# A change to a kernel

A Trainium2 kernel in Tile for eight cores. Each change is traced through the code before it is run; then its result is given, and at the end why.

## The inputs

From the reference program:

~~~python
D_MODEL = 1024
BATCH = 1
SEQ = 1024
DEPTH = 2
D_MIX = D_MODEL
DN_HEADS = 4
DN_HEAD_DIM = 128
DN_WIDTH = DN_HEADS * DN_HEAD_DIM
DN_CONV = 4
CHUNK = 64
SC_WIDTH = D_MIX - DN_WIDTH
SC_GROUPS = 4
SC_GROUP_DIM = SC_WIDTH // SC_GROUPS
SC_CONV = 3
D_FF = ((8 * D_MODEL + 3 * 256 - 1) // (3 * 256)) * 256
W_IN_COLS = 4 * DN_WIDTH + 2 * DN_HEADS + 3 * SC_WIDTH
EPS = 1e-6
kernel_name = 'hybrid_gdn_shortconv_swiglu'
_drawn_inputs = setup_float32
def setup_float32(seed: int = 0) -> dict:
    key = jax.random.key(0)
    ks = jax.random.split(key, 16)
    f32 = jnp.float32
    def nrm(k, shape, scale):
        return jax.random.normal(k, shape, f32) * scale
    def gain(k, shape):
        return 1.0 + 0.02 * jax.random.normal(k, shape, f32)
    x = nrm(ks[0], (BATCH, SEQ, D_MODEL), 1.0)
    norm1_g = gain(ks[1], (DEPTH, D_MODEL))
    w_in = nrm(ks[2], (DEPTH, D_MODEL, W_IN_COLS), D_MODEL ** -0.5)
    dn_conv_w = nrm(ks[3], (DEPTH, DN_CONV, 3 * DN_WIDTH), DN_CONV ** -0.5)
    dn_a_log = jnp.log(jax.random.uniform(ks[4], (DEPTH, DN_HEADS), f32, 1.0, 16.0))
    dt = jnp.exp(jax.random.uniform(ks[5], (DEPTH, DN_HEADS), f32, math.log(1e-3), math.log(1e-1)))
    dn_dt_bias = dt + jnp.log(-jnp.expm1(-dt))
    dn_norm_g = gain(ks[6], (DEPTH, DN_HEAD_DIM))
    sc_conv_w = nrm(ks[7], (DEPTH, SC_CONV, SC_WIDTH), SC_CONV ** -0.5)
    sc_norm_g = gain(ks[8], (DEPTH, SC_WIDTH))
    w_out = nrm(ks[9], (DEPTH, D_MIX, D_MODEL), D_MIX ** -0.5)
    norm2_g = gain(ks[10], (DEPTH, D_MODEL))
    ffn_w_gate = nrm(ks[11], (DEPTH, D_MODEL, D_FF), D_MODEL ** -0.5)
    ffn_w_up = nrm(ks[12], (DEPTH, D_MODEL, D_FF), D_MODEL ** -0.5)
    ffn_w_down = nrm(ks[13], (DEPTH, D_FF, D_MODEL), D_FF ** -0.5)
    final_norm_g = gain(ks[14], (D_MODEL,))
    return {'x': x, 'norm1_g': norm1_g, 'w_in': w_in, 'dn_conv_w': dn_conv_w,
            'dn_a_log': dn_a_log, 'dn_dt_bias': dn_dt_bias, 'dn_norm_g': dn_norm_g,
            'sc_conv_w': sc_conv_w, 'sc_norm_g': sc_norm_g, 'w_out': w_out,
            'norm2_g': norm2_g, 'ffn_w_gate': ffn_w_gate, 'ffn_w_up': ffn_w_up,
            'ffn_w_down': ffn_w_down, 'final_norm_g': final_norm_g}
def setup_float32(seed=0):
    import zlib
    import numpy as np
    out = dict(_drawn_inputs(seed))
    spreads = {}
    factors = {'dn_norm_g': 5.197, 'sc_norm_g': 3.296, 'norm2_g': 3.07, 'final_norm_g': 2.871}
    for name, (base, spread) in spreads.items():
        noise = np.random.default_rng([zlib.crc32(name.encode()), seed]).standard_normal(out[name].shape)
        drawn = base * np.exp(spread * noise) if base else spread * noise
        out[name] = __import__('jax').numpy.asarray(drawn.astype(out[name].dtype))
    for name, factor in factors.items():
        out[name] = (out[name] * factor).astype(out[name].dtype)
    return out
def setup_inputs():
    return {k: jnp.asarray(v).astype(jnp.bfloat16) for k, v in setup_float32(0).items()}
~~~

## The kernel

This version passes the check below. Parts that the changes do not touch are left out, as marked.

~~~python
import contextlib
import math
import concourse.bass as bass
from concourse import mybir
from concourse.libnrt import PhysicalAddress, get_dma_mask_from_physical, logical_to_physical_core_id
G8 = [list(range(8))]
AF = mybir.ActivationFunctionType
ALU = mybir.AluOpType
F32 = mybir.dt.float32
BF = mybir.dt.bfloat16
EPS = 1e-6
ET = mybir.EngineType
def input_shard_spec():
    h4 = ("core_a", "core_b")
    a8 = ("core_a", "core_b", "hbm")
    return {
        "dn_a_log": (None, h4),
        "dn_dt_bias": (None, h4),
        "sc_conv_w": (None, None, h4),
        "sc_norm_g": (None, h4),
        "ffn_w_gate": (None, None, a8),
        "ffn_w_up": (None, None, a8),
        "ffn_w_down": (None, a8, None),
    }
T_K, T_Q, T_V, T_Z, T_GC, T_HV, T_GB = range(7)
FT = [(0, 128), (128, 128), (256, 96)]
def kernel(tc, ins, outs):
# ... lines 28 to 42 left out
    ):
        order.enter_context(tc.manual_schedule(engines={ET.PE, ET.Activation, ET.DVE, ET.Pool, ET.SP}))
        def ps(dtype=F32, cols=512, name="ps"):
            return pp.tile([128, cols], dtype, tag="ps", name=name)
        c_one = cp.tile([128, 1], F32, name="c_one")
        dve.memset(c_one[:], 1.0)
        warm = cp.tile([128, 1], F32, name="warm")
        x_bf = wp.tile([128, 1024], BF, name="x_bf", tag="xbf")
        parn = [cp.tile([128, 128], BF, name=f"parn{i}") for i in range(2)]
        dve.memset(parn[0][:], 0.0)
        dve.memset(parn[1][:], 0.0)
        par = cp.tile([128, 128], BF, name="par")
# ... lines 55 to 61 left out
        hs = cp.tile([128, 4], BF, name="hs")
        def load_params():
            h_pl = nc.gpsimd.partition_id() // 2
            pool.dma_start(out=par[0:24, :], in_=ins["dn_conv_w"][:, :, :].rearrange("l t (j w) -> (l t j) w", j=3)[:, bass.ds(h_pl * 128, 128)])
            pool.dma_start(out=par[24:30, :], in_=ins["sc_conv_w"][:, :, :].rearrange("l t c -> (l t) c"))
            pool.dma_start(out=par[30:32, :], in_=ins["dn_norm_g"][:, :])
            pool.dma_start(out=par[32:34, :], in_=ins["sc_norm_g"][:, :])
        offs = {T_K: 512, T_Q: 0, T_V: 1024, T_Z: 1536, T_GB: 2056, T_GC: 2568, T_HV: 3080}
        wab8 = [cp.tile([128, 8, 8], BF, name=f"wab8_{l}") for l in range(2)]
        def load_wab(l):
            nc.sync.dma_start(out=wab8[l][:], in_=ins["w_in"][l, :, 2048:2056].rearrange("(k p) c -> p k c", p=128))
        load_wab(0)
        def hold(t, src):
            if src is not None:
                nc.sync.dma_start(out=t, in_=src)
        def load_win(l, t, lo, hi):
            for i in range(lo, hi):
                nc.sync.dma_start(
                    out=t[:, :, i, :],
                    in_=ins["w_in"][l, :, bass.ds(h_sp * 128 + offs[i], 128)].rearrange("(k p) c -> p k c", p=128),
                )
        def win_tile(l):
            return cp.tile([128, 8, 7, 128], BF, name=f"win_{l}", tag="win")
        win = win_tile(0)
        load_win(0, win, 0, 3)
        def load_wout(l, after):
            t = cp.tile([128, 8, 1024], BF, name=f"wout_{l}", tag="wout")
            hold(t[0:1, 0, 0:1], after)
            nc.sync.dma_start(out=t[:], in_=ins["w_out"][l].rearrange("(k p) c -> p k c", p=128))
            return t
        def load_wgu(l, after):
            r = []
            for nm in ("gate", "up"):
                t = cp.tile([128, 8, 352], BF, name=f"w{nm}_{l}", tag="w" + nm)
                hold(t[0:1, 0, 0:1], after)
                nc.sync.dma_start(out=t[:], in_=ins["ffn_w_" + nm][l].rearrange("(k p) c -> p k c", p=128))
                r.append(t)
            return r
        def load_wd(l, after):
            t = cp.tile([128, 3, 1024], BF, name=f"wd_{l}", tag="wd")
            for m, (o, n) in enumerate(FT):
                hold(t[0:1, m, 0:1], after)
                nc.sync.dma_start(out=t[0:n, m, :], in_=ins["ffn_w_down"][l, o : o + n, :])
            return t
        def tri(name, op, base, cm, step, fill, on, dtype):
            t = cp.tile([128, 128], dtype, name=name)
            pool.memset(t[:], on)
            pool.affine_select(out=t[:], in_=t[:], pattern=[[step, 128]], compare_op=op, fill=fill,
                               base=base, channel_multiplier=cm)
            return t
        ident = tri("ident", ALU.is_equal, 0, 1, -1, 0.0, 1.0, BF)
        load_params()
        wab0 = [cp.tile([128, 8, 128], BF, name=f"wab_{l}") for l in range(2)]
        ones = cp.tile([128, 128], BF, name="ones")
        dve.memset(ones[:], 1.0)
        zeros = cp.tile([128, 512], BF, name="zeros")
        dve.memset(zeros[:], 0.0)
        onesm = cp.tile([128, 128], BF, name="onesm")
        dve.memset(onesm[:], 1.0 / 128)
        onese = cp.tile([128, 128], BF, name="onese")
        dve.memset(onese[:], EPS * 128)
        onef = cp.tile([128, 128], F32, name="onef")
        dve.memset(onef[:], 1.0)
        mhalf = cp.tile([128, 4], F32, name="mhalf")
        dve.memset(mhalf[:], -0.5)
        c_eps = cp.tile([128, 1], F32, name="c_eps")
        dve.memset(c_eps[:], EPS)
        c_oeps = cp.tile([128, 1], F32, name="c_oeps")
        dve.memset(c_oeps[:], EPS * 128 * EPS)
        par8 = cp.tile([128, 4, 2], F32, name="par8")
        dve.memset(par8[:, :, 0:1], 1.0)
        dve.memset(par8[:, :, 1:2], 0.0)
        first_half = cp.tile([128, 1], F32, name="first_half")
        dve.tensor_copy(first_half[:], par8[:].rearrange("p a b -> p (a b)")[:, bass.ds(pid_v, 1)])
        identF = cp.tile([128, 128], F32, name="identF")
        dve.tensor_copy(identF[:], ident[:])
        def per_g(shape, name):
            return [cp.tile(shape, BF, name=f"{name}{g}") for g in range(2)]
# ... lines 140 to 143 left out
        ysend = [cp.tile([128, 8, 8, 64], BF, name="ysend")] * 2
        yrecv = [cp.tile([128, 8, 8, 64], BF, name="yrecv")] * 2
        s_all = []
        for l in range(2):
            s_all.append(cp.tile([128, 9, 128], BF, name=f"s_all{l}"))
        osend = cp.tile([128, 2, 8, 64], BF, name="osend")
        orecv = cp.tile([128, 2, 8, 64], BF, name="orecv")
        for g in range(2):
            dve.memset(own8[g][:, :, :, 0:3], 0.0)
        def norm_sq(g):
            sq = rp.tile([128, 512], BF, name="sq", tag="sq")
            act.activation(sq[:], x[:, g].rearrange("p k t -> p (k t)"), AF.Square)
            return sq
        def norm_gain(g, col):
            xg = rp.tile([128, 8, 64], F32, name="xg", tag="xg")
            pool.tensor_tensor(xg[:], x[:, g], ncol[:, col : col + 8].unsqueeze(2).to_broadcast([128, 8, 64]), ALU.mult)
            return xg
        def norm_rows(sq):
            p = ps(cols=8, name="msc")
            for k in range(8):
                pe.matmul(p[0:64, 0:1], sq[:, 64 * k : 64 * k + 64], ones[:, 0:1], start=(k == 0), stop=(k == 7))
            m = rp.tile([64, 1], F32, name="ms", tag="ms")
            dve.tensor_scalar(m[:], p[0:64, 0:1], 1.0 / 1024, EPS, ALU.mult, ALU.add)
            return m
        def norm_dg(m):
            r = rp.tile([64, 1], F32, name="rstd", tag="rstd")
            pool.tensor_tensor(r[:], m[:], mhalf[0:64, 0:1], ALU.pow)
            dg = rp.tile([64, 64], F32, name="dg", tag="dg")
            dve.tensor_scalar_mul(dg[:], identF[0:64, 0:64], r[:])
            return dg
        def norm_bc(dg):
            rb = ps(cols=64, name="rb")
            pe.matmul(rb[:], onef[0:64, :], dg[:], start=True, stop=True)
            return lambda s: rb[:, 32 * s : 32 * s + 32]
        def norm_lnexp(sq):
            p = ps(cols=64, name="msb")
            for k in range(8):
                pe.matmul(p[:], ones[:], sq[:, 64 * k : 64 * k + 64], start=(k == 0), stop=(k == 7))
            r = rp.tile([128, 64], F32, name="nrs", tag="nrs")
            act.activation(r[:], p[:], AF.Abs_reciprocal_sqrt, scale=1.0 / 1024, bias=c_eps[:])
            return r[:]
        def bck(rb, lo, hi, n=8):
            return rb[:, lo:hi].unsqueeze(1).to_broadcast([128, n, hi - lo])
        def cpy(p, o, i):
            if p == 0:
                dve.tensor_copy(o, i)
            else:
                act.activation(o, i, AF.Copy)
        def prep_mix(g, xg, rb):
            ov = own8[g][:].rearrange("p (h s) k c -> p s h k c", s=2)
            for s in range(2):
                dve.tensor_tensor(ov[:, s, 0, :, 3:35], xg[:, :, 32 * s : 32 * s + 32], bck(rb(s), 0, 32), ALU.mult)
                if s and g:
                    dve.tensor_copy(ov[:, 1, 0, :, 0:3], ov[:, 0, 0, :, 32:35])
                act.activation(ov[:, s, 1], ov[:, s, 0], AF.Copy)
            for hh in range(2, 4):
                dve.tensor_copy(own8[g][:, 2 * hh : 2 * hh + 2], own8[g][:, 0:2])
        def a2a(cc, sem, dst, src, pat):
            inc = cc.remote_dma_broadcast_einops(dst, src, remote_sem=cc.sems[sem], rearrange=pat)
            cc.wait_inc(cc.sems[sem], inc, acquire=[dst])
        def send_own(cc, sem, g):
            a2a(cc, sem, hT1[g][:], own8[g][:], "R p S k f -> S p R k f")
        for l in range(2):
            dve.memset(wab0[l][:], 0.0)
        x = cp.tile([128, 2, 8, 64], F32, name="x")
        sq_t = wp.tile([128, 1024], BF, name="sq_t", tag="lg")
        ss = wp.tile([128, 1], F32, name="ss")
        act.activation(sq_t[:], x_bf[:], AF.Square, accum_out=ss[:])
        pcol = cp.tile([128, 34], F32, name="pcol")
        ncol = cp.tile([128, 40], F32, name="ncol")
# ... lines 214 to 217 left out
        rs0 = wp.tile([128, 1], F32, name="rs0")
# ... lines 219 to 225 left out
        def xT(i, g):
            return xTs[i][:].rearrange("p (k s g t) -> p k s g t", k=4, s=2, g=2)[:, :, :, g, :]
        def st(ap):
            return ap.rearrange("p k (s t) -> p k s t", s=2)
        def gain0(g):
            for i in range(2):
                dve.tensor_tensor(st(xg0s[g][:, 4 * i : 4 * i + 4]), xT(i, g),
                                  ncol[:, 4 * i : 4 * i + 4].unsqueeze(2).unsqueeze(3).to_broadcast([128, 4, 2, 32]), ALU.mult)
        def keep_warm0(n):
            p = ps(name="warmp")
            for i in range(n):
                pe.matmul(p[:], ones[:], zeros[:], start=True, stop=True)
        xg0s = [rp.tile([128, 8, 64], F32, name="xg", tag="xg") for g in range(2)]
        keep_warm0(2)
        gain0(0)
        dg0 = wp.tile([128, 128], F32, name="dg0")
# ... lines 242 to 262 left out
        def make_wab(l):
            t = wab0[l]
            for j in range(2):
                dve.tensor_copy(t[:, :, j : j + 1], wab8[l][:, :, bass.ds(h_v + 4 * j, 1)])
            wab.append(t)
        for l in range(2):
            diag.append(cp.tile([128, 15, 128], BF, name=f"diag_{l}"))
        def make_diag(l, lo=0, hi=15):
            for j in range(lo, hi):
                col = 12 * l + 3 * (j % 4) + (1, 0, 2)[j // 4] if j < 12 else 24 + 3 * l + j - 12
                dve.tensor_scalar(diag[l][:, j, :], ident[:], pcol[:, col : col + 1], 0.5 if j < 12 else 1.0, ALU.mult, ALU.mult)
        make_wab(0)
        dve.tensor_copy(pcol[:], parT2[:, 0:34])
        parT3 = ps(BF, 128, "parT3")
        pe.transpose(parT3[:], parn[1][:], ident[:])
        dve.tensor_copy(ncol[:, 16:40], parT3[:, 16:40])
        hsf = cp.tile([128, 4], F32, name="hsf")
        dve.tensor_copy(hsf[:], hs[:])
        nega = cp.tile([128, 2], F32, name="nega")
        act.preload_act_table_set("exp_and_others")
        act.activation(nega[:], hsf[:, 0:2], AF.Exp)
        dve.tensor_scalar_mul(nega[:], nega[:], -1.0)
        halfg = cp.tile([128, 2], F32, name="halfg")
        dve.tensor_scalar_mul(halfg[:], pcol[:, 30:32], 0.5)
        make_diag(0, 0, 4)
        Uf = tri("Uf", ALU.is_ge, 0, -1, 1, 0.0, 1.0, F32)
        SLf = tri("SLf", ALU.is_gt, 0, 1, -1, 0.0, 1.0, F32)
        SLb = tri("SLb", ALU.is_gt, 0, 1, -1, 0.0, 1.0, BF)
        for l in range(2):
            pool.memset(s_all[l][:, 0:1, :], 0.0)
        bdm = cp.tile([128, 128], BF, name="bdm")
        obm = cp.tile([128, 128], BF, name="obm")
        def make_masks():
            dve.memset(bdm[:], 0.0)
            for b in range(4):
                sl = slice(32 * b, 32 * b + 32)
                dve.memset(bdm[sl, sl], 1.0)
            dve.tensor_tensor(bdm[:], bdm[:], SLb[:], ALU.mult)
            dve.tensor_tensor(obm[:], SLb[:], bdm[:], ALU.subtract)
        def cs(c):
            return slice(128 * c, 128 * c + 128)
        def bcm(t, n):
            return t[:].unsqueeze(1).to_broadcast([128, n, 128])
        def c4(ap, n=4):
            return ap.rearrange("p (a b) -> p a b", a=n)
        class Mixer:
            def __init__(self, l, W):
                self.l, self.W = l, W
                self.bufs = {i: wp.tile([128, 515], BF, name=f"pb{i}", tag=f"pb{i}") for i in (T_K, T_Q, T_V, T_GC)}
                self.cv = wp.tile([128, 515], BF, name="cv", tag="cv")
                self.gbt = wp.tile([128, 512], BF, name="gbt", tag="gbt")
                self.zs = wp.tile([128, 512], BF, name="zs", tag="zs")
                self.abrow = [wp.tile([128, 256], F32, name=f"abrow{g}", tag=f"dargT_{g}") for g in range(2)]
                self.so = {i: [wp.tile([128, 256], BF, name=f"so{i}_{p}", tag=f"so{i}_{p}") for p in range(2)] for i in (T_K, T_Q, T_V)}
                self.yb = [wp.tile([128, 256], BF, name=f"yb{p}", tag=f"yb{p}") for p in range(2)]
                self.p = {}
            def mm(self, i, g, k0=0, k1=8):
                if k0 == 0:
                    self.p[i] = ps(name=f"proj{i}")
                p = self.p[i]
                for k in range(k0, k1):
                    lhs = wab[self.l][:, k, :] if i == 9 else self.W[:, k, i, :]
                    pe.matmul(p[:, 0:256].rearrange("p (r t) -> p r t", r=8), lhs, hT1[g][:, :, k, 3:35],
                              start=(k == 0), stop=(k == 7))
            def halos(self, tiles):
                self.h = ps(cols=32, name="halo")
                for n, i in enumerate(tiles):
                    for k in range(8):
                        pe.matmul(self.h[:, 4 * n : 4 * n + 3], self.W[:, k, i, :], hT1[1][:, 7, k, 0:3], start=(k == 0), stop=(k == 7))
                bufs = self.bufs
                for n, i in enumerate(tiles):
                    if i in bufs:
                        dve.tensor_copy(bufs[i][:, 0:3], self.h[:, 4 * n : 4 * n + 3])
                    else:
                        dve.tensor_tensor(self.cv[:, 0:3], self.h[:, 4 * n : 4 * n + 3], bufs[T_GC][:, 0:3], ALU.mult)
            def evac(self, i, g):
                bufs, p = self.bufs, self.p[i]
                sl = slice(256 * g, 256 * g + 256)
                bl = slice(3 + 256 * g, 259 + 256 * g)
                if i in (T_K, T_V):
                    dve.tensor_copy(bufs[i][:, bl], p[:, 0:256])
                elif i in (T_Q, T_GC):
                    act.activation(bufs[i][:, bl], p[:, 0:256], AF.Copy)
                elif i == T_HV:
                    dve.tensor_tensor(self.cv[:, bl], p[:, 0:256], bufs[T_GC][:, bl], ALU.mult)
                elif i == T_GB:
                    act.activation(self.gbt[:, sl], p[:, 0:256], AF.Copy)
                elif i == T_Z:
                    zt = rp.tile([128, 256], F32, name="zt", tag="zt")
                    act.activation(zt[:], p[:, 0:256], AF.Tanh, scale=0.5)
                    self.zfin = lambda: dve.scalar_tensor_tensor(self.zs[:, sl], zt[:], 1.0, p[:, 0:256], ALU.add, ALU.mult)
                    if g == 0:
                        self.zfin()
                elif i == 9:
                    cpy(g, self.abrow[g][:], p[:, 0:256])
            def proj(self, i, g):
                self.mm(i, g)
                self.evac(i, g)
            def conv(self, buf, off, taps, d0, p, lo, hi):
                c = ps(cols=256, name="conv")
                for j in range(taps):
                    b = off + j + 256 * p
                    pe.matmul(c[:, lo:hi], diag[self.l][:, d0 + j, :], buf[:, b + lo : b + hi], start=(j == 0), stop=(j == taps - 1))
                return c
            def silu(self, i, p, lo=0, hi=256):
                self.silu_b(i, p, self.silu_a(i, p, lo, hi), lo, hi)
            def silu_a(self, i, p, lo=0, hi=256):
                return self.conv(self.bufs[i], 0, 4, {T_K: 0, T_Q: 4, T_V: 8}[i], p, lo, hi)
            def silu_b(self, i, p, c, lo=0, hi=256):
                th = rp.tile([128, 256], F32, name="th", tag="th")
                act.activation(th[:, lo:hi], c[:, lo:hi], AF.Tanh)
                dve.scalar_tensor_tensor(self.so[i][p][:, lo:hi], th[:, lo:hi], 1.0, c[:, lo:hi], ALU.add, ALU.mult)
            def silu3(self, i):
                d0 = {T_K: 0, T_Q: 4, T_V: 8}[i]
                c = self.conv(self.bufs[i], 0, 4, d0, 0, 0, 3)
                m = rp.tile([128, 3], F32, name="m3", tag="m3")
                dve.tensor_scalar_max(m[:], c[:, 0:3], -40.0)
                act.activation(m[:], m[:], AF.Exp, scale=-2.0)
                act.activation(m[:], m[:], AF.Ln, bias=c_one[:])
                act.activation(m[:], m[:], AF.Exp, scale=-1.0)
                dve.scalar_tensor_tensor(self.so[i][0][:, 0:3], c[:, 0:3], 2.0, m[:], ALU.mult, ALU.mult)
            def short(self, p, lo=0, hi=256):
                c = self.conv(self.cv, 1, 3, 12, p, lo, hi)
                dve.tensor_tensor(self.yb[p][:, lo:hi], c[:, lo:hi], self.gbt[:, 256 * p + lo : 256 * p + hi], ALU.mult)
        def keep_warm(n):
            if n == 0:
                return
            p = ps(name="warmp")
            for i in range(n):
                pe.matmul(p[:], ident[:], diag[0][:, 0:4, :].rearrange("p a b -> p (a b)"), start=True, stop=True)
        order.close()
        order.enter_context(tc.manual_schedule(engines={ET.PE, ET.Activation, ET.DVE, ET.SP}))
        class Scal:
            def __init__(self, l, p):
                self.l, self.p = l, p
                def t(nm, n=2):
                    return wp.tile([128, n], F32, name=f"{nm}_{p}", tag=f"{nm}_{p}")
                self.av, self.aab, self.ae, self.g = t("av"), t("aab"), t("ae"), t("g")
                self.bcl, self.beta, self.rk2, self.rk, self.sV, self.sK, self.sA = (
                    t("bcl"), t("beta"), t("rk2"), t("rk"), t("sV"), t("sK"), t("sA"))
                self.cum, self.ecol, self.ssk = t("cum"), t("ecol", 6), t("ssk")
                def m(nm, dt=BF):
                    return wp.tile([128, 256], dt, name=f"{nm}_{p}", tag=f"{nm}_{p}")
                self.Dec, self.DecT, self.ecum = m("Dec"), m("DecT"), m("ecum")
                self.darg, self.dargT, self.cumr = m("darg", F32), m("dargT", F32), m("cumr", F32)
            def cols(self, abrow):
                self.abp = ps(cols=4, name="abp")
                for c in range(2):
                    pe.matmul(self.abp[:, 2 * c : 2 * c + 2], abrow[:, cs(c)], identF[:, 0:2], start=True, stop=True)
            def logs(self):
                a2 = self.abp[:].rearrange("p (a b) -> p a b", b=2)
                l = self.l
                dve.tensor_scalar_add(self.av[:], a2[:, :, 1], hsf[:, 2 + l : 3 + l])
                dve.scalar_tensor_tensor(self.aab[:], self.av[:], -1.0, self.av[:], ALU.mult, ALU.min)
                dve.tensor_scalar_max(self.bcl[:], a2[:, :, 0], -80.0)
                act.activation(self.ae[:], self.aab[:], AF.Exp)
                act.activation(self.ae[:], self.ae[:], AF.Ln, bias=c_one[:])
                act.activation(self.bcl[:], self.bcl[:], AF.Exp, scale=-1.0)
            def logs2(self):
                l = self.l
                dve.scalar_tensor_tensor(self.g[:], self.av[:], 0.0, self.ae[:], ALU.max, ALU.add)
                dve.tensor_scalar_mul(self.g[:], self.g[:], nega[:, l : l + 1])
                dve.tensor_scalar_add(self.bcl[:], self.bcl[:], 1.0)
                dve.reciprocal(self.beta[:], self.bcl[:])
            def cums(self):
                self.cps = ps(cols=8, name="cps")
                g = self.g
                pe.matmul(self.cps[:, 0:2], Uf[:], g[:], start=True, stop=True)
                pe.matmul(self.cps[:, 2:4], onef[:], g[:], start=True, stop=True)
                pe.matmul(self.cps[:, 4:6], SLf[:], g[:], start=True, stop=True)
                self.cump = ps(cols=256, name="cump")
                for c in range(2):
                    pe.matmul(self.cump[:, cs(c)], g[:, c : c + 1].to_broadcast([128, 128]), Uf[:], start=True, stop=True)
                dve.tensor_copy(self.cum[:], self.cps[:, 0:2])
                for c in range(2):
                    dve.tensor_scalar(self.darg[:, cs(c)], self.cump[:, cs(c)], self.cum[:, c : c + 1], 0.0, ALU.subtract, ALU.max)
            def decays(self):
                act.activation(self.ecol[:], self.cps[:, 0:6], AF.Exp)
                act.activation(self.Dec[:], self.darg[:], AF.Exp, scale=-1.0)
                act.activation(self.cumr[:], self.cump[:], AF.Copy)
            def decays2(self):
                for c in range(2):
                    pool.tensor_scalar(self.dargT[:, cs(c)], self.cumr[:, cs(c)], self.cum[:, c : c + 1], 0.0, ALU.subtract, ALU.min)
            def decays3(self):
                act.activation(self.ecum[:], self.cumr[:], AF.Exp)
                act.activation(self.DecT[:], self.dargT[:], AF.Exp)
                pool.affine_select(out=c4(self.DecT[:], 2), in_=c4(self.DecT[:], 2), pattern=[[0, 2], [1, 128]], compare_op=ALU.is_ge,
                                   fill=0.0, base=0, channel_multiplier=-1)
            def knorm(self, cks):
                dve.tensor_scalar_add(self.ssk[:], cks, EPS)
                dve.reciprocal(self.rk2[:], self.ssk[:])
                dve.scalar_tensor_tensor(self.sA[:], self.beta[:], -1.0, self.rk2[:], ALU.mult, ALU.mult)
                pool.tensor_tensor(self.rk[:], self.ssk[:], mhalf[:, 0:2], ALU.pow)
            def knorm2(self):
                dve.tensor_tensor(self.sK[:], self.sA[:], self.ecol[:, 0:2], ALU.mult)
                dve.tensor_tensor(self.sV[:], self.beta[:], self.rk[:], ALU.mult)
        def pr(p):
            return slice(256 * p, 256 * p + 256)
        def g0_steps(l, m):
            sc = Scal(l, 0)
            def s0():
                m.proj(9, 0)
            def s1():
                m.proj(T_K, 0)
            def s2():
                m.mm(T_Q, 0)
            def s3():
                m.mm(T_V, 0)
            def s4():
                m.evac(T_Q, 0)
                m.evac(T_V, 0)
                m.silu(T_K, 0, 3, 256)
                sc.cols(m.abrow[0])
                m.proj(T_Z, 0)
                m.silu(T_Q, 0, 3, 256)
                m.silu(T_V, 0, 3, 256)
                act.preload_act_table_set("natural_log_exp_and_others")
                sc.logs()
                sc.logs2()
                m.proj(T_GC, 0)
                m.proj(T_HV, 0)
            return sc, [s0, s1] if l == 0 else [s0, s1, s2, s3, s4]
        mx = Mixer(0, win)
        sc0, steps = g0_steps(0, mx)
        for f in steps:
            f()
        for l in range(2):
            proj, mm, evac = mx.proj, mx.mm, mx.evac
            sc1 = Scal(l, 1)
            scs = [sc0, sc1]
            kT, qT, vT = mx.so[T_K], mx.so[T_Q], mx.so[T_V]
            def two(name, shape=(128, 256), tag=None):
                return [wp.tile(list(shape), BF, name=f"{name}{p}", tag=f"{tag or name}{p}") for p in range(2)]
            At, ksq, Adt, Aot, Ad, ktok, Kd = two("At"), two("ksq"), two("Adt"), two("Aot"), two("Ad"), two("ktok"), two("Kd")
            Rr = two("Rr", (128, 2, 256))
            qsq, qdec, qkT = two("qsq"), two("qdec"), two("qkT")
            Gp, Xs, Xps, Ps, Pts = ([None, None] for _ in range(5))
            MMs, Mts, M2s, Rs, R1p = ([None, None] for _ in range(5))
            def tok(col):
                return col.unsqueeze(2).to_broadcast([128, 2, 128])
            def gram(p):
                act.activation(ksq[p][:], kT[p][:], AF.Square)
                Gp[p] = ps(cols=264, name="Gp")
                for c in range(2):
                    pe.matmul(Gp[p][:, cs(c)], kT[p][:, cs(c)], kT[p][:, cs(c)], start=(c == 0), stop=(c == 1))
                for c in range(2):
                    pe.matmul(Gp[p][:, 256 + c : 257 + c], ksq[p][:, cs(c)], ones[:, 0:1], start=(c == 0), stop=(c == 1))
            def adt(p):
                for c in range(2):
                    dve.scalar_tensor_tensor(At[p][:, cs(c)], Gp[p][:, cs(c)], scs[p].sA[:, c : c + 1], scs[p].Dec[:, cs(c)], ALU.mult, ALU.mult)
                dve.tensor_tensor(c4(Adt[p][:], 2), c4(At[p][:], 2), bcm(bdm, 2), ALU.mult)
                pool.tensor_tensor(c4(Aot[p][:], 2), c4(At[p][:], 2), bcm(obm, 2), ALU.mult)
            def solve_start(p):
                Ap = ps(BF, 256, "Ap")
                for c in range(2):
                    pe.transpose(Ap[:, cs(c)], Adt[p][:, cs(c)], ident[:])
                act.activation(Ad[p][:], Ap[:], AF.Copy)
                X = rp.tile([128, 256], BF, name="X", tag=f"X{p}")
                dve.tensor_tensor(c4(X[:], 2), c4(Ap[:], 2), bcm(ident, 2), ALU.add)
                Xs[p] = X
                Ps[p], Pts[p] = Ad[p][:], Adt[p][:]
            def solve_x0(p):
                Xps[p] = ps(cols=256, name="Xp")
                pe.matmul(Xps[p][:], ident[:], Xs[p][:], start=True, stop=True)
            nxtP = [None, None]
            def level(p, lev):
                Ptp = ps(cols=512 if p == 0 else 256, name="Ptp")
                last = lev == 3
                for c in range(2):
                    pe.matmul(Ptp[:, cs(c)], Ps[p][:, cs(c)], Pts[p][:, cs(c)], start=(c == 0), stop=(c == 1 and (last or p == 1)))
                PP = rp.tile([128, 512], BF, name="PP", tag=f"PP{p}")
                if p == 0:
                    if not last:
                        for c in range(2):
                            pe.matmul(Ptp[:, cs(2 + c)], Pts[p][:, cs(c)], Ps[p][:, cs(c)], start=False, stop=(c == 1))
                    w = 256 if last else 512
                    act.activation(PP[:, 0:w], Ptp[:, 0:w], AF.Copy)
                else:
                    act.activation(PP[:, 0:256], Ptp[:], AF.Copy)
                    if not last:
# ... lines 543 to 547 left out
            def xstep(p):
                PP = nxtP[p]
                Pts[p], Ps[p] = PP[:, 0:256], PP[:, 256:512]
                for c in range(2):
                    pe.matmul(Xps[p][:, cs(c)], Pts[p][:, cs(c)], Xs[p][:, cs(c)], start=False, stop=(c == 1), skip_group_check=True)
                X = rp.tile([128, 256], BF, name="X", tag=f"X{p}")
                cpy(p, X[:], Xps[p][:])
                Xs[p] = X
            def blocks(p):
# ... lines 557 to 561 left out
                M = wp.tile([128, 256], BF, name="M", tag=f"M{p}")
                Mt = wp.tile([128, 256], BF, name="Mt", tag=f"Mt{p}")
# ... lines 564 to 570 left out
            def evR(p):
                Rs[p] = [rp.tile([128, 256], BF, name="R", tag=f"R{p}{c}") for c in range(2)]
                for c in range(2):
                    cpy(c, Rs[p][c][:], R1p[p][c][:])
            def rstep(p, mats):
                for c in range(2):
                    pe.matmul(R1p[p][c][:], mats[p][:, cs(c)], Rs[p][c][:], start=False, stop=True, skip_group_check=True)
                evR(p)
            def square(p):
                M2p = ps(cols=256, name="M2p")
                for c in range(2):
                    pe.matmul(M2p[:, cs(c)], Mts[p][:, cs(c)], MMs[p][:, cs(c)], start=(c == 0), stop=(c == 1))
                M2s[p] = wp.tile([128, 256], BF, name="M2", tag=f"M2{p}")
                cpy(1, M2s[p][:], M2p[:])
            def ktrans(p):
                kp = ps(BF, 256, "kp")
                for c in range(2):
                    pe.transpose(kp[:, cs(c)], kT[p][:, cs(c)], ident[:])
                act.activation(ktok[p][:], kp[:], AF.Copy)
                dve.tensor_tensor(scs[p].sK[:], scs[p].sA[:], scs[p].ecol[:, 0:2], ALU.mult)
                pool.tensor_tensor(Rr[p][:, :, 128:256], c4(ktok[p][:], 2), tok(scs[p].sK[:]), ALU.mult)
                pool.tensor_tensor(c4(Kd[p][:], 2), c4(ktok[p][:], 2), tok(scs[p].ecol[:, 4:6]), ALU.mult)
            def vtrans(p):
                vp = ps(BF, 256, "vp")
                for c in range(2):
                    pe.transpose(vp[:, cs(c)], vT[p][:, cs(c)], ident[:])
                dve.tensor_tensor(scs[p].sV[:], scs[p].beta[:], scs[p].rk[:], ALU.mult)
                dve.tensor_tensor(Rr[p][:, :, 0:128], c4(vp[:], 2), tok(scs[p].sV[:]), ALU.mult)
            def qk(p):
                QKp = ps(cols=256, name="QKp")
                for c in range(2):
                    pe.matmul(QKp[:, cs(c)], kT[p][:, cs(c)], qT[p][:, cs(c)], start=(c == 0), stop=(c == 1))
                dve.tensor_tensor(qkT[p][:], QKp[:], scs[p].DecT[:], ALU.mult)
                pool.tensor_tensor(qdec[p][:], qT[p][:], scs[p].ecum[:], ALU.mult)
                pool.tensor_tensor(qsq[p][:], qT[p][:], qT[p][:], ALU.mult)
            def half(i, lo, g=1):
                mm(i, g, lo, lo + 4)
                if lo:
                    evac(i, g)
            units = [lambda: half(T_GB, 0, 0), lambda: half(T_GB, 4, 0), lambda: half(T_V, 0), lambda: half(T_V, 4),
                     lambda: mx.silu(T_V, 1), lambda: vtrans(1), lambda: half(T_Q, 0), lambda: half(T_Q, 4), lambda: mx.silu(T_Q, 1),
                     lambda: mx.short(0), lambda: half(T_GC, 0), lambda: half(T_GC, 4), lambda: half(T_HV, 0), lambda: half(T_HV, 4),
                     lambda: half(T_GB, 0), lambda: half(T_GB, 4), lambda: mx.short(1), lambda: half(T_Z, 0), lambda: half(T_Z, 4)]
            extra = []
            if l == 0:
                for i in (T_Q, T_V, T_GC, T_HV):
                    extra += [lambda i=i: half(i, 0, 0), lambda i=i: half(i, 4, 0)]
                extra += [lambda: mx.silu(T_V, 0, 3, 256), lambda: mx.silu(T_Q, 0, 3, 256), lambda: half(T_Z, 0, 0), lambda: half(T_Z, 4, 0)]
            def more(n=1):
                for _ in range(min(n, len(extra))):
                    extra.pop(0)()
            def fill(n=1):
                for _ in range(n):
                    units.pop(0)()
            xch = contextlib.ExitStack()
            cc = xch.enter_context(tc.collective(
                replica_groups=G8, shared_outs=[s_all[l][:, 1:9, :], orecv[:], hTF[0][:], hTF[1][:]], sems=8))
            mx.halos([T_K])
            mm(9, 1)
            if l == 0:
                sc0.cols(mx.abrow[0])
                mx.silu(T_K, 0)
                act.preload_act_table_set("natural_log_exp_and_others")
                evac(9, 1)
                sc0.logs()
                sc0.logs2()
                more(2)
            else:
                mx.silu3(T_K)
                evac(9, 1)
            sc0.cums()
            gram(0)
            more(1)
            sc0.decays()
            mm(T_K, 1, 0, 4)
            sc1.cols(mx.abrow[1])
            mm(T_K, 1, 4, 8)
            more(1)
            if l == 0:
                make_masks()
            scs[0].knorm(Gp[0][:, 256:258])
            sc1.logs()
            act.preload_act_table_set("exp_and_others")
            evac(T_K, 1)
            adt(0)
            sc0.decays2()
            sc1.logs2()
            fill()
            more(1)
            c1 = mx.silu_a(T_K, 1)
            if l == 0:
                make_diag(0, 4, 15)
            solve_start(0)
            more(1)
            fill()
            mx.silu_b(T_K, 1, c1)
            sc1.cums()
            gram(1)
            act.activation(sc1.ecol[:], sc1.cps[:, 0:6], AF.Exp)
            more(1)
            solve_x0(0)
            sc0.decays3()
            act.activation(sc1.Dec[:], sc1.darg[:], AF.Exp, scale=-1.0)
            level(0, 0)
            scs[1].knorm(Gp[1][:, 256:258])
            more(1)
            fill(2)
            xstep(0)
            adt(1)
            act.activation(sc1.cumr[:], sc1.cump[:], AF.Copy)
            level(0, 1)
            more(1)
            fill()
            ktrans(0)
            xstep(0)
            level(0, 2)
            more(1)
            fill()
            solve_start(1)
            more(len(extra))
            mx.halos([T_Q, T_V, T_GC, T_HV])
            solve_x0(1)
            level(1, 0)
            fill()
            xstep(0)
            level(0, 3)
            mx.silu(T_V, 0, 0, 3)
            fill()
            xstep(1)
            xstep(0)
            vtrans(0)
            level(1, 1)
            fill()
            blocks(0)
            fill()
            xstep(1)
            level(1, 2)
            ktrans(1)
            square(0)
            rstep(0, MMs)
            fill()
            xstep(1)
            level(1, 3)
            sc1.decays2()
            rstep(0, M2s)
            fill()
            xstep(1)
            mx.silu(T_Q, 0, 0, 3)
            fill()
            blocks(1)
            fill()
            sc1.decays3()
            Mn = wp.tile([128, 512], BF, name="Mn", tag="Mn")
            Qt = two("Qt")
            QP = wp.tile([128, 4, 256], BF, name="QP", tag="actT1")
            def u(c):
                return Rs[c // 2][c % 2][:, 0:128]
            def w_(c):
                return Rs[c // 2][c % 2][:, 128:256]
            def trans(p):
                Mnp = ps(cols=256, name="Mnp")
                for c in range(2):
                    pe.matmul(Mnp[:, cs(c)], w_(2 * p + c), Kd[p][:, cs(c)], start=(c == 0), stop=(c == 1))
                for c in range(2):
                    dve.scalar_tensor_tensor(Mn[:, cs(2 * p + c)], ident[:], scs[p].ecol[:, 2 + c : 3 + c], Mnp[:, cs(c)], ALU.mult, ALU.add)
            def state(n):
                kd = Kd[n // 2][:, cs(n % 2)]
                w = 128 if n == 3 else 256
                st = ps(cols=w, name="st")
                if n == 0:
                    pe.matmul(st[:, 0:128], kd, u(0), start=True, stop=False)
                    pe.matmul(st[:, 128:256], Mn[:, cs(0)], ident[:], start=False, stop=True)
                else:
                    pe.matmul(st[:], Mn[:, cs(n)], QP[:, n, 0:w], start=True, stop=False)
                    pe.matmul(st[:, 0:128], kd, u(n), start=False, stop=True)
# ... lines 746 to 750 left out
            rstep(1, MMs)
            fill(2)
            state(0)
            qk(0)
            rstep(1, M2s)
            fill()
            state(1)
            trans(1)
            qk(1)
            fill()
            ysq, yg = two("ysq", tag="Ad"), two("yg")
            act.activation(ysq[1][:], mx.yb[1][:], AF.Square)
            act.activation(yg[0][:], mx.yb[0][:], AF.Copy, scale=pcol[:, 32 + l : 33 + l])
            pool.tensor_scalar_mul(yg[1][:], mx.yb[1][:], pcol[:, 32 + l : 33 + l])
            state(2)
            fill()
            st = state(3)
            S4 = wp.tile([128, 128], BF, name="S4", tag="S4")
            dve.tensor_scalar_mul(S4[:], st[:], first_half[:])
            pool.tensor_tensor(ysq[0][:], mx.yb[0][:], mx.yb[0][:], ALU.mult)
            inc = cc.remote_dma_broadcast_einops(s_all[l][:, 1:9, :], S4[:], remote_sem=cc.sems[0], repeat="R p f -> S p R f")
            cc.wait_inc(cc.sems[0], inc, acquire=[s_all[l][:, 1:9, :]])
            fill(len(units))
            act.preload_act_table_set("abs_reciprocal_sqrt_and_small")
            Qtp = [None, None]
            for p in range(2):
# ... lines 777 to 781 left out
            def wx(i, g):
                return c4(wo[i, g][:])
            def residual(i):
                pe.matmul(wx(i, 0), identF[:], x[:, 0, 4 * i : 4 * i + 4], start=True, stop=False, skip_group_check=True)
            residual(0)
            PQ = two("PQ", tag="ktok")
# ... lines 788 to 792 left out
            rsy = wp.tile([128, 512], BF, name="rsy", tag="rsy")
# ... lines 794 to 805 left out
            def grt(ap):
                return ap.rearrange("p (r t) -> p r t", r=8)
            Ssel = wp.tile([128, 1, 128], BF, name="Ssel", tag="Ssel")
# ... lines 809 to 813 left out
            for g in range(2):
                gs = slice(32 * g, 32 * g + 32)
                dve.tensor_tensor(osend[:, 1, :, gs], grt(yg[g][:]), grt(rsy[:, pr(g)]), ALU.mult)
            mx.zfin()
            a2a(cc, 1, orecv[:, 1], osend[:, 1], "R p S f -> S p R f")
            residual(1)
            for p in range(2):
                act.activation(osq[p][:], op[p][:], AF.Square)
                pe.matmul(msp[p][:], onesm[:], osq[p][:], start=False, stop=True)
                dve.scalar_tensor_tensor(oz[p][:], op[p][:], halfg[:, l : l + 1], mx.zs[:, pr(p)], ALU.mult, ALU.mult)
            for p in range(2):
                act.activation(rs[p][:], msp[p][:], AF.Abs_reciprocal_sqrt, bias=c_oeps[:])
# ... lines 826 to 828 left out
            def wout_mm(gi, g, ii=range(2)):
                rv = orecv[:, gi].rearrange("p (h s) (g t) -> p h g s t", s=2, g=2)
                for i in ii:
                    for hh in range(4):
                        for k in range(4):
                            pe.matmul(wx(i, g)[:, k].rearrange("p (s t) -> p s t", s=2), wout[:, 4 * gi + hh, cs(4 * i + k)], rv[:, hh, g],
                                      start=(g == 1 and gi == 1 and hh == 0 and k == 0), stop=(gi == 0 and hh == 3 and k == 3), skip_group_check=True)
            keep_warm(1)
            wout_mm(1, 0)
            actT = [wp.tile([128, 3, 512], BF, name=f"actT{g}", tag=f"actT{g}") for g in range(2)]
            def gu_mm(g, m, wt, p, k0=0, k1=8):
                o, cnt = FT[m]
                for k in range(k0, k1):
                    pe.matmul(p[0:cnt, :].rearrange("p (r t) -> p r t", r=8), wt[:, k, o : o + cnt],
                              hTF[g][:, :, k, :], start=(k == 0), stop=(k == 7))
            def gu_first(k0, k1, ms=range(3)):
                for m in ms:
                    for wt, p in zip((wg, wu), gups[m]):
                        gu_mm(0, m, wt, p, k0, k1)
            for g in range(2):
                wout_mm(0, g)
                if g == 0:
                    for i in range(2):
                        wo[i, 1] = ps(cols=256, name="wop")
                    wout_mm(1, 1, (0,))
                else:
                    keep_warm(4)
                sq = rp.tile([128, 512], BF, name="sq", tag="sq")
                for i in range(2):
                    xs = x[:, g, 4 * i : 4 * i + 4] if g else wx(i, 0)
                    if g:
                        dve.tensor_tensor(xs, xs, wx(i, 1), ALU.add)
                    act.activation(sq[:, pr(i)].rearrange("p (k t) -> p k t", k=4), xs, AF.Square)
                xg = rp.tile([128, 8, 64], F32, name="xg", tag="xg")
# ... lines 863 to 884 left out
            def gu_act(g, m, gp, up):
                o, cnt = FT[m]
                sg = rp.tile([128, 512], BF, name="sg", tag="sg")
                act.activation(sg[0:cnt, :], gp[0:cnt, :], AF.Silu)
                dve.tensor_tensor(actT[g][0:cnt, m, :], up[0:cnt, :], sg[0:cnt, :], ALU.mult)
            def down(g, k0, k1):
                for k in range(k0, k1):
                    p = ps(name="dp")
                    for m, (o, cnt) in enumerate(FT):
                        pe.matmul(p[:], wd[0:cnt, m, cs(k)], actT[g][0:cnt, m, :], start=(m == 0), stop=(m == 2))
                    cpy(k % 2, ysend[g][:, :, k, :], p[:].rearrange("p (r t) -> p r t", r=8))
            def y_send(cc, sem, g, k0, k1):
                a2a(cc, sem, yrecv[g][:, :, k0:k1, :], ysend[g][:, :, k0:k1, :], "R p S k f -> S p R k f")
            def halves(t):
                return t[:].rearrange("p r k t -> p r (k t)").rearrange("p r (s k t) -> p r s k t", s=2, k=8)
            def down_half(s):
                yv = halves(ysend[1])
                for kp in range(4):
                    p = ps(name="dp")
                    for j in range(2):
                        for m, (o, cnt) in enumerate(FT):
                            av = actT[1][0:cnt, m, :].rearrange("p (r s t) -> p r s t", r=8, s=2)[:, :, s, :]
                            pe.matmul(p[:, pr(j)].rearrange("p (r t) -> p r t", r=8), wd[0:cnt, m, cs(2 * kp + j)], av,
                                      start=(j == 0 and m == 0), stop=(j == 1 and m == 2))
                    cpy(kp % 2, yv[:, :, s, 2 * kp : 2 * kp + 2, :], p[:].rearrange("p (j r t) -> p r j t", j=2, r=8))
            def y_send_half(cc, sem, s):
                n = slice(256 * s, 256 * s + 256)
                a2a(cc, sem, yrecv[1][:].rearrange("p r k t -> p r (k t)")[:, :, n], ysend[1][:].rearrange("p r k t -> p r (k t)")[:, :, n], "R p S f -> S p R f")
            def fold(g, k0, k1):
                n = 64 * (k1 - k0)
                p = ps(cols=n, name="yp")
                for r in range(8):
                    pe.matmul(p[:], ident[:], yrecv[g][:, r, k0:k1, :].rearrange("p k t -> p (k t)"), start=(r == 0), stop=(r == 7))
                xs = x[:, g, k0:k1, :].rearrange("p k t -> p (k t)")
                dve.tensor_tensor(xs, xs, p[:], ALU.add)
# ... lines 920 to 934 left out
            if l == 1:
                fo = wp.tile([128, 8, 64], BF, name="fo")
                fin = cp.tile([128, 8, 1024], BF, name="fin", tag="wout")
                fr = wp.tile([128, 1], F32, name="fr")
                rows = [slice(0, 64), slice(64, 96), slice(96, 128)]
                held = wp.tile([1, 1], BF, name="held")
            def to_tokens(rows, xt, sq):
                n = rows.stop - rows.start
                ms, p = ps(cols=8, name="fms"), [ps(BF, 512, "fT") for i in range(2)]
                for k in range(8):
                    pe.matmul(ms[rows, 0:1], sq[:, n * k : n * k + n], ones[:, 0:1], start=(k == 0), stop=(k == 7))
                for k in range(8):
                    pe.transpose(p[k // 4][rows, cs(k % 4)], xt[:, k, :], ident[:])
                return p, ms
            def normalize(rows, p, ms):
                if rows.start == 0:
                    dve.tensor_scalar(fr[rows], ms[rows, 0:1], 1.0 / 1024, EPS, ALU.mult, ALU.add)
                    pool.tensor_tensor(fr[rows], fr[rows], mhalf[rows, 0:1], ALU.pow)
                else:
                    act.activation(fr[rows], ms[rows, 0:1], AF.Abs_reciprocal_sqrt, scale=1.0 / 1024, bias=c_eps[rows])
                dve.tensor_scalar_mul(fin[rows, 0, 0:512], p[0][rows], fr[rows])
                act.activation(fin[rows, 0, 512:1024], p[1][rows], AF.Copy, scale=fr[rows])
            def write(q):
                g, s = q // 2, q % 2
                nc.sync.dma_start(
                    out=out[0, 512 * s + 256 * g : 512 * s + 256 * g + 256, :].rearrange("(r t) d -> t r d", t=32),
                    in_=fin[32 * q : 32 * q + 32],
                )
# ... lines 963 to 975 left out
            def write1():
                nc.sync.dma_start(out=held[:], in_=yrecv[1][0:1, 7, 7, 63:64])
                write(1)
            order.close()
            order.enter_context(tc.manual_schedule(engines={ET.PE, ET.Activation, ET.DVE, ET.Pool, ET.SP}))
            for m in range(3):
# ... lines 982 to 990 left out
                if m == 1:
                    sq = rp.tile([128, 512], BF, name="sq", tag="sq")
# ... lines 993 to 1002 left out
            def step(n=1):
                for _ in range(min(n, len(nxt))):
                    nxt.pop(0)()
            ypc = [yrecv[1][:, :, 0:4, :], yrecv[1][:, :, 4:6, :], yrecv[1][:, :, 6:8, :]]
            if l == 0:
                dg = norm_dg(ms0)
                with tc.collective(replica_groups=G8, shared_outs=[hT1[0][:], hT1[1][:], *ypc], sems=5) as cc:
# ... lines 1010 to 1024 left out
                    sq = rp.tile([128, 512], BF, name="sq", tag="sq")
                    xg1 = rp.tile([128, 8, 64], F32, name="xg", tag="xg")
# ... lines 1027 to 1041 left out
            else:
                yv = [yrecv[1][:].rearrange("p r k t -> p r (k t)")[:, :, 256 * i : 256 * i + 256] for i in range(2)]
                with tc.collective(replica_groups=G8, shared_outs=[*yv, *[fin[q, 1:8] for q in rows]], sems=5) as cc:
# ... lines 1045 to 1051 left out
                    for i in range(2):
                        fx = wp.tile([128, 8, 32], BF, name=f"fx{i}")
                        sq = rp.tile([128, 256], BF, name="sq", tag="sq")
# ... lines 1055 to 1066 left out
~~~

## The check

Each version is built for the chip and then run in the instruction-level simulator with its race detector on. The run must end, and the outputs must be finite and agree with the reference within bounds. A version can fail by a data race, a semaphore race, a deadlock, NaN or inf, wrong values, a read of memory that it has not written, or a refusal by the build. The simulator fills memory that was never written with NaN and refuses most reads of bytes that still belong to an earlier tile. Tile gives a tile its slot at its first write; tiles of one tag take their slots in the order in which the code first writes them, while other ready work may be reordered; a deadlock over slots is found when the kernel is built.

## Change 1, to the kernel above

~~~diff
--- before.py
+++ after.py
@@ -279,12 +279,11 @@
         hsf = cp.tile([128, 4], F32, name="hsf")
         dve.tensor_copy(hsf[:], hs[:])
         nega = cp.tile([128, 2], F32, name="nega")
-        act.preload_act_table_set("exp_and_others")
+        act.preload_act_table_set("natural_log_exp_and_others")
         act.activation(nega[:], hsf[:, 0:2], AF.Exp)
         dve.tensor_scalar_mul(nega[:], nega[:], -1.0)
         halfg = cp.tile([128, 2], F32, name="halfg")
         dve.tensor_scalar_mul(halfg[:], pcol[:, 30:32], 0.5)
-        make_diag(0, 0, 4)
         Uf = tri("Uf", ALU.is_ge, 0, -1, 1, 0.0, 1.0, F32)
         SLf = tri("SLf", ALU.is_gt, 0, 1, -1, 0.0, 1.0, F32)
         SLb = tri("SLb", ALU.is_gt, 0, 1, -1, 0.0, 1.0, BF)
@@ -481,11 +480,9 @@
                 sc.logs2()
                 m.proj(T_GC, 0)
                 m.proj(T_HV, 0)
-            return sc, [s0, s1] if l == 0 else [s0, s1, s2, s3, s4]
+            return sc, [s0, s1, s2, s3, s4]
         mx = Mixer(0, win)
-        sc0, steps = g0_steps(0, mx)
-        for f in steps:
-            f()
+        sc0 = Scal(0, 0)
         for l in range(2):
             proj, mm, evac = mx.proj, mx.mm, mx.evac
             sc1 = Scal(l, 1)
@@ -625,44 +622,62 @@
             xch = contextlib.ExitStack()
             cc = xch.enter_context(tc.collective(
                 replica_groups=G8, shared_outs=[s_all[l][:, 1:9, :], orecv[:], hTF[0][:], hTF[1][:]], sems=8))
-            mx.halos([T_K])
-            mm(9, 1)
             if l == 0:
+                proj(9, 0)
+                make_diag(0, 0, 4)
+                mm(T_K, 0)
                 sc0.cols(mx.abrow[0])
-                mx.silu(T_K, 0)
-                act.preload_act_table_set("natural_log_exp_and_others")
+                evac(T_K, 0)
+                mx.halos([T_K])
+                sc0.logs()
+                mm(9, 1)
+                c0 = mx.silu_a(T_K, 0)
                 evac(9, 1)
-                sc0.logs()
                 sc0.logs2()
-                more(2)
+                more(1)
+                sc1.cols(mx.abrow[1])
+                sc0.cums()
+                sc1.logs()
+                sc1.logs2()
+                sc0.decays()
+                make_diag(0, 4, 15)
+                act.preload_act_table_set("exp_and_others")
+                more(1)
+                mm(T_K, 1)
+                mx.silu_b(T_K, 0, c0)
+                evac(T_K, 1)
+                more(1)
+                gram(0)
+                scs[0].knorm(Gp[0][:, 256:258])
+                make_masks()
+                c1 = mx.silu_a(T_K, 1)
+                adt(0)
+                sc0.decays2()
+                fill()
+                solve_start(0)
+                fill()
             else:
+                mx.halos([T_K])
+                mm(9, 1)
                 mx.silu3(T_K)
                 evac(9, 1)
-            sc0.cums()
-            gram(0)
-            more(1)
-            sc0.decays()
-            mm(T_K, 1, 0, 4)
-            sc1.cols(mx.abrow[1])
-            mm(T_K, 1, 4, 8)
-            more(1)
-            if l == 0:
-                make_masks()
-            scs[0].knorm(Gp[0][:, 256:258])
-            sc1.logs()
-            act.preload_act_table_set("exp_and_others")
-            evac(T_K, 1)
-            adt(0)
-            sc0.decays2()
-            sc1.logs2()
-            fill()
-            more(1)
-            c1 = mx.silu_a(T_K, 1)
-            if l == 0:
-                make_diag(0, 4, 15)
-            solve_start(0)
-            more(1)
-            fill()
+                sc0.cums()
+                gram(0)
+                sc0.decays()
+                mm(T_K, 1, 0, 4)
+                sc1.cols(mx.abrow[1])
+                mm(T_K, 1, 4, 8)
+                scs[0].knorm(Gp[0][:, 256:258])
+                sc1.logs()
+                act.preload_act_table_set("exp_and_others")
+                evac(T_K, 1)
+                adt(0)
+                sc0.decays2()
+                sc1.logs2()
+                fill()
+                c1 = mx.silu_a(T_K, 1)
+                solve_start(0)
+                fill()
             mx.silu_b(T_K, 1, c1)
             sc1.cums()
             gram(1)
~~~

### Trace

1. The hunks, in order.
 - Hunk 1: the ACT preload before `nega` names `natural_log_exp_and_others`. `make_diag(0, 0, 4)`, which writes `diag[0][:, 0:4]`, leaves this place.
 - Hunk 2: `g0_steps` always returns five steps. Layer 0 no longer runs `s0` and `s1`; `sc0 = Scal(0, 0)` is built directly.
 - Hunk 3: the opening of the mixer splits by layer. Layer 0 is reordered around `proj(9, 0)`, `mm(T_K, 0)`, `halos`, the two `Scal` objects, `make_diag`, `make_masks`, `more` and `fill`. Layer 1 gets its own copy. Touched: tag `ps`, `abrow`, `bufs[T_K]`, `so[T_K][0]`, `diag[0]`, `bdm`, `obm`.

2. Hunk 1, table. Does any ACT function run under a set that lacks it? `nega` needs `Exp`. The Trainium skill's page on ScalarE puts both exp and ln in `natural_log_exp_and_others`. After it come Copy evacuations, the Exp and Ln of `sc0.logs()` and `sc1.logs()`, and the Exp and Copy of `sc0.decays()`. Then `exp_and_others` is preloaded, and the first Tanh is in `mx.silu_b(T_K, 0, c0)`, after that preload. No Ln follows in the shared layer-0 lines that are printed up to the next preload. The same page says the back end puts a load before every activation that needs one, so a bad preload would cost time only.

3. Hunk 1, `diag[0]`. Who reads slots 0 to 3 first? Printed readers are `conv` and `keep_warm`. No printed call of either lies between the old place and the new one. In layer 0 the write `make_diag(0, 0, 4)` comes before `c0 = mx.silu_a(T_K, 0)`, whose `d0` is 0. Slots 4 to 14 are written by `make_diag(0, 4, 15)`. Their first reader is `silu(T_V, 1)`, the fifth unit, traced in step 7 to a later place. The source `pcol` is written before both.

4. Hunk 2. `g0_steps` with l = 0 is no longer called, and its remaining call for layer 1 is in lines left out; for l = 1 the old conditional also chose the five steps. `Scal(0, 0)` is the object that `g0_steps(0, mx)` built, after the same `Mixer`, so the tags are requested in the same order. The removed work was `proj(9, 0)` and `proj(T_K, 0)`. The new branch has `proj(9, 0)`, `mm(T_K, 0)` and `evac(T_K, 0)`, so nothing is missing.

5. K path of layer 0. Is `bufs[T_K]` complete before the convolution? `evac(T_K, 0)` writes columns 3 to 258, `mx.halos([T_K])` writes 0 to 2. `silu_a(T_K, 0)` reads columns j to j+255 for j = 0..3, so 0 to 258. Both writes precede it. Then `mm(T_K, 1)` takes a fresh `self.p[T_K]`, after the first was evacuated, and `evac(T_K, 1)` writes 259 to 514. `silu_a(T_K, 1)` reads 256 to 514, all written by then. `silu_b(T_K, 0, c0)` writes all 256 columns of `so[T_K][0]` before `gram(0)` reads `kT[0]`.

6. Scalars of layer 0. `abrow[0]` is written in `proj(9, 0)` on DVE and read by `sc0.cols`. `abp` feeds `sc0.logs()`, which writes `av`, `ae`, `bcl`; `sc0.logs2()` writes `g` and `beta`. `sc0.cums()` follows and reads `g`. `evac(9, 1)` writes `abrow[1]` before `sc1.cols`, then `sc1.logs()` and `sc1.logs2()`. `sc0.decays()` reads `cps`, `darg`, `cump`, all from `cums`. `knorm` reads `Gp[0][:, 256:258]` after `gram(0)` and `beta` after `logs2`. `adt(0)` reads `sA`, `Dec`, `bdm`, `obm`; `make_masks()` stands two lines before it. Could `dargT` overwrite `abrow`, since both use tag `dargT_0`? `sc0.decays2()` is the first write of `dargT` and comes after `sc0.cols`; for half 1, `sc1.decays2()` comes far later than `sc1.cols`. Tile's release of `abrow` waits for its accessors, which are all earlier.

7. `self.p[i]` is keyed by tile kind only, so can an extra and a unit of one kind interleave? `extra` has 12 entries for layer 0.
 - Three `more(1)`: T_Q low, T_Q high, T_V low (all g = 0).
 - Two `fill()`: T_GB low and high, g = 0.
 - Common part: `more(1)` after `gram(1)` runs T_V high, evacuating g = 0.
 - After `level(0, 0)`: `more(1)` is T_GC low; `fill(2)` is T_V low and high for g = 1. The earlier T_V pair is already closed.
 - After `level(0, 1)`: T_GC high, then unit `silu(T_V, 1)`; it reads columns 256 to 514 of `bufs[T_V]`, written in both halves.
 - After `level(0, 2)`: T_HV low, then `vtrans(1)`, whose `rk` comes from the earlier `scs[1].knorm`.
 - `more(len(extra))`: T_HV high, both silus, both T_Z halves, before `halos` of the rest.
 T_GC high precedes T_HV high, so `cv` reads a written `bufs[T_GC]`. The T_Q and T_GC units of g = 1 come after everything in `extra`. Two fills before the common part match the two of the old code, so the unit count downstream is unchanged.

8. PSUM slots. Does the long-lived `c0` exhaust tag `ps`? The `bufs` of that pool is left out; the skill's page on PSUM gives 8 banks per partition. First writes in order: proj9 g0, projK g0, abp0, halo, proj9 g1, c0, projQ, abp1, cps0, cump0, projK g1. At `cump0` the tiles whose last access can still be ahead are c0, projQ, abp1, cps0, cump0. With projK g1 that makes at most six by issue, and abp1, cps0 and cump0 end with accesses issued before `mm(T_K, 1)`. Later: projV, Gp0, c1, GB and Ap, where Gp0 ends in `adt(0)`. After that cps1, cump1, Gp1, Xp0, Ptp join as before, with one projection open. The exact pool depth cannot be read, but the new peaks are no higher than that later peak.

9. Engine cycles. DVE order is the abrow copy, four diag writes, `evac(T_K, 0)`, halo copy, `logs`, `logs2`. PE order is proj9, projK, abp0, halo, proj9 g1, conv. `cols` needs only the first DVE copy; conv needs diag and the halo copy. ACT runs the exponentials of `logs`, then `evac(9, 1)`, which needs only proj9 g1. `logs2` waits on ACT, `cums` on `logs2`, and PE has nothing before `cums` that waits on `darg`. `sc1.logs()` on ACT precedes `sc0.decays()`, and its input abp1 is ahead of cps0 on PE. DVE writes `darg` before `sc1.logs()`, needing only PE work already queued. Each wait points backwards, so no cycle appears.

10. The collective. Reads of `hT1[0]` now occur after `tc.collective` opens. They do not touch `shared_outs`, and the T_GB and extra units already read `hT1[0]` there. No wait or increment was removed. The arrival waits for `hT1` are in lines left out and untouched.

11. Layer 1 branch. Line by line it equals the old sequence with `more` (empty `extra`) and the layer-0 conditions removed: halos, `silu3`, `evac`, `cums`, `gram`, `decays`, both K halves, `knorm`, `logs`, `evac`, `adt`, `fill`, `silu_a`, `solve_start`, `fill`. Arithmetic and dtypes are unchanged in both layers.

12. Weighing. No fault was found. The riskiest new access is the PSUM tile `c0` held across `cums` and `decays`; `mx.silu_b(T_K, 0, c0)` stands before `gram(0)` and frees it while few banks are in use. The shared `self.p` is the next risk, closed by the order in step 7. The forecast is that the version passes, with the left-out pool depth as the residual doubt.

Verdict before the run: it passes the check (chance of passing: 88 in 100).

### Result

The version passed the check.

## Why change 1 passed

A near version read memory that it had not written, or went out of bounds:

~~~text
concourse.bass_interp.WorkerFailure: Worker process crashed during simulation: 1 (exit code 1), 4 (exit code 1)
Worker 1 raised RuntimeError: Attempt to read data for sbuf tensor yb1_332 (id: 83) accessed memory that's uninitialized
(The other workers' errors are in this exception's `raised`, and on stderr.)
~~~

From that version to this one:

~~~diff
--- before.py
+++ after.py
@@ -654,6 +654,7 @@
                 adt(0)
                 sc0.decays2()
-                more(1)
+                fill()
                 solve_start(0)
+                fill()
             else:
                 mx.halos([T_K])
~~~

The easiest thing to break was the position in `units`, a list of 19 consumed only by `units.pop(0)()`. `mx.short(1)`, the 17th, writes `mx.yb[1]`; `act.activation(ysq[1][:], mx.yb[1][:], AF.Square)` reads it.

In the new layer-0 branch the two `fill()` around `solve_start(0)` consume two units. The common lines then bring the count to 4 after `level(0, 0)`, 6 after `ktrans(0)`, 9 after `level(1, 1)`, 14 after `blocks(1)`, 16 at the `fill(2)` behind `rstep(1, MMs)` and 17 after `rstep(1, M2s)`. That one is `mx.short(1)`. The fill after `qk(1)` makes 18, then comes the Square.

The near version had `more(1)` and no second `fill()`, so two units fewer: 16 at the Square, with `mx.short(1)` due only at the fill after `state(2)`. Its message names `yb1_332` as uninitialized, which fits. No instruction is named: the reader is that Square or `pool.tensor_scalar_mul(yg[1][:], mx.yb[1][:], ...)`, and both stand before the fill after `state(2)`, so the cause is the same for either.

The lines left out can hide no `fill` on this path: 18 plus the one after `state(2)` is exactly 19, and another pop would fail on an empty list. The rule, that Tile orders a read after a write only if the code issues the write first, follows from code and message. On a chip: not run.

The trace in hindsight. The forecast was right. Step 7 decided it, with "Two fills before the common part match the two of the old code": recounted, the old layer-0 opening has two as well, and 19 units come out exact. The step counted the units only to `vtrans(1)`, placed the T_Q and T_GC units of g = 1 after `extra`, and never reached `mx.short(1)` or `yb`, whose margin is one unit.

Step 8 rested on a left-out pool depth, and its "no higher than that later peak" was a guess; step 4 relied on the unprinted layer-1 call. The pass settles, at the build and in the simulator, the doubts about slots and about `c0`. Step 12 ranked `c0` as riskiest, although the near version broke on the unit count.

To carry over. When a change rewrites a sequence that pops queued work by position, recount the pops on each branch up to the first reader of each queued result, here from the opening of layer 0 to the Square of `yb[1]`.
